# A change to a kernel

A Trainium2 kernel in Tile. Each change is traced through the code before it is run; then its result is given, and at the end why.

## The inputs

From the reference program:

~~~python
D_MODEL = 1024
BATCH = 1
SEQ = 1024
DEPTH = 1
MLA_HEADS = 8
MLA_Q_LORA = 256
MLA_KV_LORA = 128
MLA_NOPE = 64
MLA_ROPE = 32
MLA_V = 64
ROPE_THETA = 10000.0
Q_BLOCK = 128
GDN_HEADS = 4
GDN_DK = 128
GDN_DV = 128
GDN_CONV = 5
GDN_CHUNK = 64
D_FF = 4 * D_MODEL
EPS = 1e-6
MLA_WIDTH = MLA_HEADS * MLA_V
GDN_QK = GDN_HEADS * GDN_DK
GDN_WIDTH = GDN_HEADS * GDN_DV
GDN_QKV = 2 * GDN_QK + GDN_WIDTH
IN_SPLITS = (MLA_Q_LORA, MLA_KV_LORA, MLA_ROPE, GDN_QKV,
             GDN_HEADS, GDN_HEADS, GDN_HEADS, GDN_HEADS,
             GDN_WIDTH, D_MODEL, D_MODEL)
D_IN = (MLA_Q_LORA + MLA_KV_LORA + MLA_ROPE + GDN_QKV + 4 * GDN_HEADS
        + GDN_WIDTH + 2 * D_MODEL)
kernel_name = "hybrid_mla_gdn_gated_merge_encoder"
_drawn_inputs = setup_inputs
def setup_inputs(seed: int = 0) -> dict:
    key = jax.random.key(seed)
    ks = jax.random.split(key, 24)
    f32 = jnp.float32
    def nrm(k, shape, fan_in):
        return jax.random.normal(k, shape, f32) * (fan_in ** -0.5)
    def gain(k, shape):
        return 1.0 + 0.01 * jax.random.normal(k, shape, f32)
    x = jax.random.normal(ks[0], (BATCH, SEQ, D_MODEL), f32)
    offset = jax.random.randint(ks[1], (BATCH, 1), 0, 1024, dtype=jnp.int32)
    positions = (jnp.arange(SEQ, dtype=jnp.int32)[None, :] + offset).astype(jnp.int32)
    a_f = jax.random.uniform(ks[10], (DEPTH, GDN_HEADS), f32, 1.0, 16.0)
    a_b = jax.random.uniform(ks[11], (DEPTH, GDN_HEADS), f32, 1.0, 16.0)
    dt_f = jnp.exp(jax.random.uniform(ks[12], (DEPTH, GDN_HEADS), f32, math.log(1e-3), math.log(1e-1)))
    dt_b = jnp.exp(jax.random.uniform(ks[13], (DEPTH, GDN_HEADS), f32, math.log(1e-3), math.log(1e-1)))
    return {
        "x": x,
        "positions": positions,
        "norm1_w": gain(ks[2], (DEPTH, D_MODEL)),
        "w_in": nrm(ks[3], (DEPTH, D_MODEL, D_IN), D_MODEL),
        "q_norm_w": gain(ks[4], (DEPTH, MLA_Q_LORA)),
        "w_uq": nrm(ks[5], (DEPTH, MLA_Q_LORA, MLA_HEADS * (MLA_NOPE + MLA_ROPE)), MLA_Q_LORA),
        "kv_norm_w": gain(ks[6], (DEPTH, MLA_KV_LORA)),
        "w_ukv": nrm(ks[7], (DEPTH, MLA_KV_LORA, MLA_HEADS * (MLA_NOPE + MLA_V)), MLA_KV_LORA),
        "conv_w": nrm(ks[8], (DEPTH, GDN_CONV, GDN_QKV), GDN_CONV),
        "a_log_f": jnp.log(a_f),
        "dt_bias_f": dt_f + jnp.log(-jnp.expm1(-dt_f)),
        "a_log_b": jnp.log(a_b),
        "dt_bias_b": dt_b + jnp.log(-jnp.expm1(-dt_b)),
        "gdn_norm_w": gain(ks[9], (DEPTH, GDN_DV)),
        "w_proj_a": nrm(ks[14], (DEPTH, MLA_WIDTH, D_MODEL), MLA_WIDTH),
        "w_proj_b": nrm(ks[15], (DEPTH, GDN_WIDTH, D_MODEL), GDN_WIDTH),
        "w_out": nrm(ks[16], (DEPTH, D_MODEL, D_MODEL), D_MODEL),
        "norm2_w": gain(ks[17], (DEPTH, D_MODEL)),
        "w_ff1": nrm(ks[18], (DEPTH, D_MODEL, D_FF), D_MODEL),
        "w_ff2": nrm(ks[19], (DEPTH, D_FF, D_MODEL), D_FF),
        "final_norm_w": gain(ks[20], (D_MODEL,)),
    }
def setup_inputs(seed=0):
    import zlib
    import numpy as np
    out = dict(_drawn_inputs(seed))
    spreads = {}
    factors = {'norm1_w': 8.0,
     'q_norm_w': 29.255,
     'kv_norm_w': 32.392,
     'a_log_b': 4.549,
     'gdn_norm_w': 38.088,
     'norm2_w': 37.686,
     'final_norm_w': 35.236}
    for name, (base, spread) in spreads.items():
        noise = np.random.default_rng([zlib.crc32(name.encode()), seed]).standard_normal(out[name].shape)
        drawn = base * np.exp(spread * noise) if base else spread * noise
        out[name] = __import__('jax').numpy.asarray(drawn.astype(out[name].dtype))
    for name, factor in factors.items():
        out[name] = (out[name] * factor).astype(out[name].dtype)
    return out
~~~

## The kernel

This version passes the check below. Parts that the changes do not touch are left out, as marked.

~~~python
import math
from contextlib import ExitStack
import numpy as np
import concourse.bass as bass
import concourse.tile as tile
from concourse import mybir
from concourse._compat import with_exitstack
from concourse.masks import make_identity
F32 = mybir.dt.float32
F32R = mybir.dt.float32r
I32 = mybir.dt.int32
AF = mybir.ActivationFunctionType
ALU = mybir.AluOpType
AX = mybir.AxisListType
PSUM = bass.MemoryType.PSUM
DRAM = bass.MemoryType.DRAM
D = 1024
S = 1024
DFF = 4096
NH = 8
H = 4
C = 128
N = S // C
EPS = 1e-6
SCALE = 1.0 / math.sqrt(96.0)
GMIN = -120.0
MAGIC = 12582912.0
HALF = 512
ORDER = "kkkmrvGGklGtvSvvGsciiSigiigcSSgiQigQQiiQgQgQigQgiQqgigoggiKVKVViKgigogigzzqggzqKqzggV"
PIECES = tuple((i, i + 256) for i in range(0, S, 256))
K0 = 6
LEAD, LAG = 3, 2
VS, VS2 = (3, 4), (0, 1)
HQ = 0
NP = (4, 4, 4, 4, 3, 3, 2, 0)
NUNIT = 32
NFILL = 5
class Mem:
    def __init__(self, pool, tag, n):
        self.pool, self.tag, self.n = pool, tag, n
        self.live, self.k, self.peak = 0, 0, 0
    def alloc(self, r=False):
        self.live += 1
        self.k += 1
        self.peak = max(self.peak, self.live)
        assert self.live <= self.n, "no room"
        t = self.pool.tile([128, 1024], F32R if r else F32, tag=self.tag,
                           name=f"{self.tag}{self.k}", bufs=self.n)
        return Buf(self, t, r)
    def pair(self):
        return self.alloc(True), self.alloc(True)
class Buf:
    def __init__(self, mem, t, r):
        self.mem = mem
        self.r = t if r else None
        self.ap = t.bitcast(F32) if r else t
    def free(self):
        self.mem.live -= 1
def bc(ap, n):
    return ap.unsqueeze(2).to_broadcast([ap.shape[0], ap.shape[1], n])
def bcm(ap, n):
    return ap.unsqueeze(1).to_broadcast([ap.shape[0], n, ap.shape[1]])
@with_exitstack
def block_kernel(ctx: ExitStack, tc: tile.TileContext, xT, pos, cpar, gpar, w_in, w_uq, w_ukv,
                 w_proj, w_out, w_ff1, w_ff2, out):
    nc = tc.nc
    V, G, A, T = nc.vector, nc.gpsimd, nc.scalar, nc.tensor
    cp = ctx.enter_context(tc.tile_pool(name="cp", bufs=1))
    wp = ctx.enter_context(tc.tile_pool(name="wp", bufs=1))
    psA = ctx.enter_context(tc.tile_pool(name="psA", bufs=2, space=PSUM))
    psB = ctx.enter_context(tc.tile_pool(name="psB", bufs=4, space=PSUM))
    dr = ctx.enter_context(tc.tile_pool(name="dr", bufs=1, space=DRAM))
    up = ctx.enter_context(tc.tile_pool(name="up", bufs=1))
    mem, fill = Mem(up, "u", NUNIT), Mem(up, "f", NFILL)
    bp = ctx.enter_context(tc.tile_pool(name="bp", bufs=1))
    sp = ctx.enter_context(tc.tile_pool(name="sp", bufs=1))
    def big(name):
        return bp.tile([128, 4096], F32, tag="b", name=name)
    def pa(name):
        return psA.tile([128, 1024], F32, tag="A", name=name)
    def pb(name):
        return psB.tile([128, 512], F32, tag="B", name=name)
    ident = cp.tile([128, 128], F32, name="ident")
    make_identity(nc, ident)
    ones = cp.tile([128, 128], F32, name="ones")
    V.memset(ones, 1.0)
    par = cp.tile([128, cpar.shape[1]], F32, name="par")
    nc.sync.dma_start(par, cpar)
    gp = cp.tile([64, 2], F32, name="gp")
    nc.sync.dma_start(gp, gpar)
    N1, N2, NF, QN, KVN, GN, CW, FREQ, PHI = 0, 8, 16, 24, 26, 27, 28, 88, 89
    def pcol(i):
        return par[:, i:i + 1]
    eps_t = cp.tile([128, 4], F32, name="eps_t")
    V.memset(eps_t[:, 0:1], EPS)
    V.memset(eps_t[:, 1:2], 128.0 * EPS * EPS)
    V.memset(eps_t[:, 2:3], 1.0)
    def wtile(src, name):
        raw = wp.tile([128, 1024], F32, tag="wraw", name=f"{name}_r", bufs=3)
        nc.sync.dma_start(raw, src)
        hi = wp.tile([128, 1024], F32R, tag="whi", name=f"{name}_h", bufs=2)
        A.copy(hi, raw)
        lo = wp.tile([128, 1024], F32R, tag="wlo", name=f"{name}_l", bufs=2)
        V.tensor_tensor(lo, raw, hi.bitcast(F32), ALU.subtract)
        return hi, lo
    HS = [slice(0, HALF), slice(HALF, 2 * HALF)]
    def mm_pass(ps, w, x, start, stop):
        for sl in HS:
            T.matmul(ps[:, sl], w, x[:, sl], start=start, stop=stop)
    def mm3(ps, w, k0, xs):
        n = len(xs)
        for k, x in enumerate(xs):
            wk = w[0][:, (k0 + k) * 128:(k0 + k + 1) * 128]
            mm_pass(ps, wk, x[0].r, k == 0, False)
            mm_pass(ps, wk, x[1].r, False, False)
        for k, x in enumerate(xs):
            mm_pass(ps, w[1][:, (k0 + k) * 128:(k0 + k + 1) * 128], x[0].r, False, k == n - 1)
    def split(h, l, src, eng=V):
        A.copy(h.r, src)
        eng.tensor_tensor(l.r, src, h.ap, ALU.subtract)
    nosync = mybir.DependencyInfo(mybir.DependencyClass.NoSync, mybir.DependencyReason.DATA)
    def ln_exp_table(after):
        pre = A.preload_act_table_set("natural_log_exp_and_others")
        tc.add_manual_dep(pre.ins, after.ins.name, nosync, reason="table")
        def before(ins):
            tc.add_manual_dep(ins.ins, pre.ins.name, nosync, reason="table")
        return before
    def rsqrt(dst, ps, scale, eps, m, t, after=None):
        before = ln_exp_table(after) if after is not None else lambda ins: None
        before(A.activation(dst, ps, AF.Ln, bias=eps, scale=scale))
        A.activation(dst, dst, AF.Exp, scale=-0.5)
        A.activation(t, dst, AF.Square)
        A.activation(m, ps, AF.Identity, bias=eps, scale=scale)
        V.scalar_tensor_tensor(t, t, -0.5, m, ALU.mult, ALU.mult)
        V.scalar_tensor_tensor(dst, t, 1.5, dst, ALU.add, ALU.mult)
    cnt = [0]
    def half(name):
        cnt[0] += 1
        return sp.tile([128, 512], F32, tag="s", name=f"{name}{cnt[0]}", bufs=4)
    def rsqrt_bc(dst, ps, scale, eps, after=None):
        for i, sl in enumerate(HS):
            rsqrt(dst.ap[:, sl], ps[:, sl], scale, eps, half("m"), half("t"),
                  None if i else after)
    w0, xt = [], []
    nw = par[:, N1:N1 + 8]
    for k in range(8):
        if k < 2:
            raw = wp.tile([128, 1024], F32, tag="wraw", name=f"wi{k}_r", bufs=3)
            w0.append(raw)
            w3, src = (x.rearrange("p (k c) -> p k c", k=8) for x in (raw, w_in[k]))
            parts = (slice(0, 2), slice(2, 8))
            nc.sync.dma_start(w3[:, parts[0]], src[:, parts[0]])
        xt.append(mem.alloc())
        nc.sync.dma_start(xt[k].ap, xT[k * 128:(k + 1) * 128, :])
        if k < 2:
            nc.sync.dma_start(w3[:, parts[1]], src[:, parts[1]])
            for ks in parts:
                V.tensor_tensor(w3[:, ks], w3[:, ks], bc(nw[:, ks], 128), ALU.mult)
    pz = [pa("ps_z0"), pa("ps_z1")]
    for i, k in [(i, k) for k in range(K0) for i in range(2)] + \
            [(i, k) for i in range(2) for k in range(K0, 8)]:
        mm_pass(pz[i], w0[i][:, k * 128:(k + 1) * 128], xt[k].ap, k == 0, k == 7)
    psn = [pb("ps_n1a"), pb("ps_n1b")]
    acc = fill.alloc()
    for k in range(8):
        sq = acc if k == 0 else fill.alloc()
        last = A.activation(sq.ap, xt[k].ap, AF.Square)
# ... lines 168 to 176 left out
    r1 = fill.alloc()
# ... lines 178 to 182 left out
    for ps, z in zip(pz, zb):
# ... lines 184 to 192 left out
    def z_tile(i):
        if i < 2:
            return zb[i]
        w = wtile(w_in[i], f"wi{i}")
        ps = pa(f"ps_z{i}")
        mm3(ps, w, 0, xs)
        return ps
    def conv_tile(dst, i, ch, slow=False):
        z = z_tile(i)
        if slow:
# ... lines 203 to 206 left out
        A.activation(dst, z, AF.Copy, scale=pcol(c + 2))
# ... lines 208 to 216 left out
    kn = cp.tile([128, 32], F32, name="kn")
    d_ks = dr.tile([H, 128, 1024], F32, name="d_ks")
    d_vs = dr.tile([H, 128, 1024], F32, name="d_vs")
    kn_last, vl, vT, qT, Gv, OFv, ZF, ZB, tabs, wts = [], [], {}, {}, {}, {}, [], [], [], {}
    late = [None]
    def stack(src, h, dram):
        t = fill.alloc()
        for q in range(2):
            pst = pb(f"ps_st{h}_{q}")
            for n in range(4):
                o = (q * 4 + n) * C
                T.transpose(pst[:, n * C:(n + 1) * C], src.ap[:, o:o + C], ident)
            A.copy(t.ap[:, HS[q]], pst)
        A.dma_start(dram[h], t.ap)
        return t
    def s_k(h):
        conv_tile(kT[h].ap, h, 4 + h)
        t = stack(kT[h], h, d_ks)
        for n in range(N):
            ins = A.activation(t.ap[:, n * C:(n + 1) * C], t.ap[:, n * C:(n + 1) * C], AF.Square,
                               accum_out=kn[:, h * N + n:h * N + n + 1])
        t.free()
        kn_last[:] = [ins]
        if h == 1:
            r1.free()
            for t in xt:
                t.free()
    zm, d_misc = [], dr.tile([16, 1024], F32, name="d_misc")
    def s_m(_):
        ps = z_tile(4)
        zm.append(mem.alloc())
        A.copy(zm[0].ap, ps)
        G.dma_start(d_misc, zm[0].ap[0:16, :])
    (i_gc, i_be, i_r, i_kd, i_cw, i_br, i_a, i_b, i_c, i_s0, i_s1, i_s2) = range(12)
    sm = cp.tile([64, 4], F32, name="sm")
    rk = cp.tile([128, 64], F32, name="rk")
    rt = cp.tile([128, 64], F32, name="rt")
    st = cp.tile([128, 6, 64], F32, name="st")
    dg = cp.tile([64, 64], F32, name="dg")
    egl = cp.tile([128, 64], F32, name="egl")
    d_vl = dr.tile([4, 64, 128], F32, name="d_vl")
    sv = cp.tile([128, 3, 64], F32, name="sv")
    lo32, hi32, rev = slice(0, 32), slice(32, 64), slice(None, None, -1)
    def L(i, p=slice(0, 64), c=slice(None)):
        t = vl[i // 8]
        return t.ap.rearrange("p (q c) -> p q c", q=8)[p, i % 8, c]
# ... lines 263 to 267 left out
        ta, tb, tcc, hor = L(i_a), L(i_b), L(i_c), L(i_s0)
        V.tensor_scalar(ta, ta, gp[:, 0:1], None, ALU.add)
        V.scalar_tensor_tensor(tb, ta, -1.0, ta, ALU.mult, ALU.max)
        A.activation(tb, tb, AF.Exp, scale=-1.0)
# ... lines 272 to 295 left out
        A.activation(kd, gc, AF.Exp, scale=-1.0, bias=sm[:, 1:2])
# ... lines 297 to 321 left out
    d_rt = dr.tile([2, 128, 1024], F32, name="d_rt")
# ... lines 323 to 355 left out
    d_g = dr.tile([H, N, 2, 64, 64], F32, name="d_g")
    SYs = []
    def s_G(h):
        t = mem.alloc()
        for q in range(2):
            psg = pb(f"ps_g{h}_{q}")
            for n in range(4):
                kc = kT[h].ap[:, (q * 4 + n) * C:(q * 4 + n + 1) * C]
                T.matmul(psg[:, n * C:(n + 1) * C], kc, kc, start=True, stop=True)
            A.copy(t.ap[:, HS[q]], psg)
        Gv[h] = t.ap.rearrange("p (n c) -> p n c", n=N)
        for f in range(2):
            G.dma_start(d_g[h, :, f].rearrange("n a b -> a n b"),
                        Gv[h][f * 64:(f + 1) * 64, :, f * 64:(f + 1) * 64])
    def s_s(_):
        SY = big("SY")
# ... lines 372 to 389 left out
    d_kr = dr.tile([64, 1024], F32, name="d_kr")
    def s_t(_):
        krs = mem.alloc()
        G.tensor_tensor(zm[0].ap[q64], zm[0].ap[q64], ang[0].ap[q64], ALU.mult)
        A.copy(krs.ap[64:96, :], zm[0].ap[96:128, :])
        A.copy(krs.ap[96:128, :], zm[0].ap[64:96, :])
        G.tensor_tensor(krs.ap[q64], krs.ap[q64], zm[0].ap[q64], ALU.add)
        A.dma_start(d_kr, krs.ap[q64])
        for t in (ang[0], krs, zm[0]):
            t.free()
    def s_v(h):
        vT[h] = mem.alloc()
        conv_tile(vT[h].ap, 5 + h, 8 + h, slow=True)
    def s_S(h):
        stack(vT[h], h, d_vs).free()
        vT[h].free()
    d_x = dr.tile([128, 64, 64], F32, name="d_x")
# ... lines 407 to 421 left out
    d_z = dr.tile([20, 128, 1024], F32, name="d_z")
    def s_g(i):
        ps = z_tile(16 + i)
        t = fill.alloc()
        late[0] = A.activation(t.ap, ps, AF.Silu if i < 4 else AF.Sigmoid)
        A.dma_start(d_z[i], t.ap)
        t.free()
    d_q = dr.tile([NH, 128, 1024], F32, name="d_q")
    d_k = dr.tile([NH // 2, 128, 1024], F32, name="d_k")
    d_v = dr.tile([8, 128, 512], F32, name="d_v")
# ... lines 432 to 439 left out
        ps = pa(name)
# ... lines 441 to 456 left out
    def s_c(i):
        if i == 0:
            lat[0] = lora_norm(9, 2, 256, QN, "ps_cq")
        else:
            lat[1] = lora_norm(11, 1, 128, KVN, "ps_ck")[0]
# ... lines 462 to 477 left out
    def s_K(h):
        if h == 0:
            wts["k"] = wtile(w_ukv, "wkv")
        psk = pa(f"ps_kk{h}")
        mm3(psk, wts["k"], h, [lat[1]])
        t = fill.alloc()
        A.copy(t.ap, psk)
        A.dma_start(d_k[h], t.ap)
        t.free()
    def s_V(i):
        for kb in (2 * i, 2 * i + 1):
            ks = slice(kb * 128, (kb + 1) * 128)
            psv = pb(f"ps_vv{kb}")
            for j, (a, b) in enumerate(((0, 0), (0, 1), (1, 0))):
                T.matmul(psv, lat[1][a].r[:, ks], wts["k"][b][:, 512:1024], start=j == 0, stop=j == 2)
            t = half("v")
            A.copy(t, psv)
            A.dma_start(d_v[kb], t)
        if i == 3:
            for t in lat[1]:
                t.free()
# ... lines 499 to 503 left out
        for p0, b0, j0 in ((64, i * 16, 0), (0, 32 + i * 16, 64)):
# ... lines 505 to 517 left out
    lo, hi = slice(0, 64), slice(64, 128)
# ... lines 519 to 567 left out
    def s_q(h):
        qT[h] = mem.alloc()
        late[0] = conv_tile(qT[h].ap, 12 + h, h, slow=True)
# ... lines 571 to 573 left out
    seen = dict.fromkeys(steps, 0)
# ... lines 575 to 577 left out
    last = late[0]
# ... lines 579 to 581 left out
    KST, VST = [mem.alloc() for _ in range(H)], [mem.alloc() for _ in range(H)]
# ... lines 583 to 585 left out
    def nh(lst, n, h):
        return lst[h].ap[:, n * C:(n + 1) * C]
    KQ = []
# ... lines 589 to 601 left out
    OT = [mem.alloc().ap for _ in range(H)]
    state = [None, None]
    hsl = [slice(h * 128, (h + 1) * 128) for h in range(H)]
    prep = {}
# ... lines 606 to 611 left out
        src = d_gc.rearrange("(d h n) c -> d n h c", d=2, h=H)[d, n]
# ... lines 613 to 616 left out
        G.affine_select(out=arv, in_=arv, pattern=[[0, H], [sg, C]], base=0,
                        channel_multiplier=-sg, compare_op=ALU.is_ge, fill=-1e6)
# ... lines 619 to 627 left out
        prep[step, d] = t0, ar, qs
    def st_k(c):
        step, d, n, cs, cols = c["key"]
        c["t1"] = mem.alloc()
        c["R"], c["vn"] = c["t1"].ap[:, 0:512], c["t1"].ap[:, 512:1024]
        if step:
            pk = pb(f"ps_k{d}_{n}")
            for h in range(H):
                T.matmul(pk[:, hsl[h]], kT[h].ap[:, cs], state[d][:, hsl[h]], start=True, stop=True)
            for h in range(H):
                V.scalar_tensor_tensor(c["R"][:, hsl[h]], pk[:, hsl[h]],
                                       st[:, i_cw, cols[h]:cols[h] + 1], nh(VST, n, h),
                                       ALU.mult, ALU.add)
# ... lines 641 to 703 left out
    def attn_scores(h, qb):
        (qh, ql), (kh, kl) = qk[h]
        qsl = slice(qb * 128, (qb + 1) * 128)
        pss = pa(f"ps_s{h}_{qb}")
        for i, (a, b) in enumerate(((qh, kh), (qh, kl), (ql, kh))):
            for sl in HS:
                T.matmul(pss[:, sl], a.r[:, qsl], b.r[:, sl], start=i == 0, stop=i == 2)
        with tc.high_priority(30):
            sx = sp.tile([128, 2], F32, tag="sx", name=f"sx{h}_{qb}", bufs=6)
            V.tensor_reduce(sx[:, 0:1], pss, AX.X, ALU.max, negate=True)
            P = mem.alloc()
            A.activation(P.ap, pss, AF.Exp, bias=sx[:, 0:1], accum_out=sx[:, 1:2])
# ... lines 716 to 718 left out
        if qb == N - 1:
            for p in qk.pop(h):
                for t in p:
                    t.free()
    def attn_transpose(h, qb):
        qp, qq = divmod(qb, 2)
        if qq == 0:
            PTs[h, qp] = [mem.pair() for _ in range(2)]
        P = Ps.pop((h, qb))
        for kg in range(2):
            pt = pb(f"ps_pt{h}_{qb}_{kg}")
            for k in range(4):
                ko = (kg * 4 + k) * 128
# ... lines 732 to 734 left out
            hv, hf_, lv = (x.rearrange("p (k c) -> p k c", k=4)[:, :, qq * 128:(qq + 1) * 128]
                           for x in (hh.r, hh.ap, ll.r))
            A.copy(hv, p3)
            V.tensor_tensor(lv, p3, hf_, ALU.subtract)
        P.free()
    def attn_out(h, qp):
        nope, rope = slice(0, 64), slice(64, 128)
        if h % 2:
            nope, rope = rope, nope
        PT = PTs.pop((h, qp))
        pso = pb(f"ps_pv{h}_{qp}")
        for kg in range(2):
            for k in range(4):
                kb = kg * 4 + k
                for i in range(2):
                    T.matmul(pso[:, 0:256], VC[kb].r[:, h * 128:(h + 1) * 128],
                             PT[kg][i].r[:, k * 256:(k + 1) * 256],
                             start=kb == 0 and i == 0, stop=kb == 7 and i == 1)
            for t in PT[kg]:
                t.free()
        tmp = sp.tile([128, 256], F32, tag="so", name=f"so{h}_{qp}", bufs=2)
        A.copy(tmp[nope], pso[rope, 0:256])
        V.tensor_tensor(OA[h // 2][nope, qp * 256:(qp + 1) * 256], pso[nope, 0:256],
                        tmp[nope], ALU.add)
    d_s = dr.tile([H, 128, 1024], F32, name="d_s")
    def spill_q():
        for h in range(H):
            A.activation(qT[h].ap, qT[h].ap, AF.Square, scale=128.0 * math.sqrt(EPS))
            nc.sync.dma_start(d_s[h], qT[h].ap)
            qT[h].free()
    VC = []
    spare = (("whi", 2), ("wlo", 2), ("wraw", 3))
    def load_v(i):
        raw = wp.tile([128, 1024], F32, tag="wraw", name=f"vr{i}", bufs=3)
        nc.sync.dma_start(raw.rearrange("p (b c) -> p b c", b=2),
                          d_v[2 * i:2 * i + 2].rearrange("b p c -> p b c"))
        for kb in (2 * i, 2 * i + 1):
            if kb < 3:
                t = wp.tile([128, 1024], F32R, tag=spare[kb][0], name=f"vc{kb}", bufs=spare[kb][1])
                t = Buf(mem, t, True)
            else:
                t = mem.alloc(True)
            VC.append(t)
            p4 = raw[:, (kb % 2) * 512:(kb % 2 + 1) * 512].rearrange("p (e t v) -> p e t v", t=2, v=64)
            v5, f5 = (x.rearrange("p (e t c) -> p e t c", t=2, c=128) for x in (t.r, t.ap))
            for t, eng in ((0, G), (1, V)):
                hs, ls = slice(t * 64, t * 64 + 64), slice(64 - t * 64, 128 - t * 64)
                A.copy(v5[:, :, t, hs], p4[:, :, t, :])
                eng.tensor_tensor(v5[:, :, t, ls], p4[:, :, t, :], f5[:, :, t, hs], ALU.subtract)
    before = ln_exp_table(last)
    for d in range(2):
        scan_prep(0, d)
    for step in range(N):
# ... lines 788 to 791 left out
        for d in range(2):
            n = step if d == 0 else N - 1 - step
            cc.append({"key": (step, d, n, slice(n * C, (n + 1) * C),
                               [d * 32 + h * N + n for h in range(H)])})
        for i, f in enumerate((st_k, st_v, st_s, st_o)):
            for c in cc:
                f(c)
            if i == 1 and step + 1 < N:
                for d in range(2):
                    scan_prep(step + 1, d)
            if i == 3 and step in VS:
                load_v(VS.index(step))
            if i == 3 and step + 2 == N:
                for t in KQ[1:3]:
                    t.free()
                for _ in load_head(0):
                    pass
            if i == 1 and step + 1 == N:
                for qb in range(LEAD):
                    attn_scores(0, qb)
# ... lines 812 to 815 left out
    def delta_norm(h):
        o = OT[h]
        t1, r = fill.alloc(), fill.alloc()
        nc.sync.dma_start(t1.ap, d_s[h])
        A.activation(r.ap, o, AF.Square)
        V.tensor_tensor(t1.ap, t1.ap, r.ap, ALU.add)
        yield
        ps = [pb(f"ps_on{h}{i}") for i in range(2)]
        for i, sl in enumerate(HS):
            T.matmul(ps[i], ones, t1.ap[:, sl], start=True, stop=True)
        yield
        for i, sl in enumerate(HS):
            rsqrt(r.ap[:, sl], ps[i], 1.0 / 128.0, eps_t[:, 1:2], half("m"), half("t"))
            yield
        nc.sync.dma_start(t1.ap, d_z[h])
# ... lines 831 to 839 left out
    OA = [OAb[:, i * 1024:(i + 1) * 1024] for i in range(4)]
    items = [(h, qb) for h in range(NH) for qb in range(N)]
    heads = [load_head(1)]
    oab = []
    def split_oa():
        for i in range(2):
            oab.append(mem.pair())
            for sl in HS:
                split_part(i, sl, G)
                yield
    def split_part(i, sl, eng=V):
        a, b = oab[i]
        A.copy(a.r[:, sl], OA[i][:, sl])
        eng.tensor_tensor(b.r[:, sl], OA[i][:, sl], a.ap[:, sl], ALU.subtract)
    for i in range(len(items) + LAG):
        if i + LEAD < len(items):
            h, qb = items[i + LEAD]
            attn_scores(h, qb)
            if qb == HQ and h:
                heads.append(load_head(h + 1) if h + 1 < NH else split_oa())
            if (h, qb) == (NH - 1, 6):
                wp0 = wtile(w_proj[0], "wp0")
        if i in VS2:
            load_v(2 + VS2.index(i))
        if i < len(items):
            attn_transpose(*items[i])
        if i >= LAG and items[i - LAG][1] % 2:
            h, qb = items[i - LAG]
            attn_out(h, qb // 2)
            if h == NH - 1:
                if qb == 5:
                    for src in OA[2:]:
                        oab.append(mem.pair())
                    split_part(2, slice(0, 1024))
                    split_part(3, slice(0, 768))
                elif qb == 7:
                    split_part(3, slice(768, 1024))
        if heads and next(heads[0], heads) is heads:
            heads.pop(0)
    assert not heads
    for t in VC[3:]:
        t.free()
    norms = [p for h in range(H) for p in [delta_norm(h)] * 6]
    part, mg = [], []
    for i in range(2):
        for m in range(8):
            if m % 2 == 0:
                w = wtile(w_proj[i * 4 + m // 2], f"wp{i}_{m}") if i + m else wp0
            sg = fill.alloc()
            nc.sync.dma_start(sg.ap, d_z[4 + i * 8 + m])
            ps = pa(f"ps_p{m}_{i}")
            mm3(ps, w, m % 2 * 4, oab[i * 4:i * 4 + 4])
            if i == 0:
                part.append(mem.alloc())
                with tc.high_priority(200):
                    V.tensor_tensor(part[m].ap, ps, sg.ap, ALU.mult)
                for p in norms[:NP[m]]:
                    next(p, None)
                del norms[:NP[m]]
            else:
                with tc.high_priority(200):
                    V.tensor_tensor(sg.ap, ps, sg.ap, ALU.mult)
                V.tensor_tensor(sg.ap, sg.ap, part[m].ap, ALU.add)
                part[m].free()
                mg.append(mem.pair())
                split(*mg[m], sg.ap)
            sg.free()
        for a, b in oab[i * 4:i * 4 + 4]:
            a.free()
            b.free()
    YB = big("YB")
    Y = [YB[:, i * 1024:(i + 1) * 1024] for i in range(4)] + [fill.alloc().ap for _ in range(4)]
    x2 = []
    xsq = fill.alloc()
    for m in range(8):
        w = wtile(w_out[m], f"wo{m}")
        nc.sync.dma_start(Y[m], xT[m * 128:(m + 1) * 128, :])
        ps = pa(f"ps_w{m}")
        mm3(ps, w, 0, mg)
        V.tensor_tensor(Y[m], ps, Y[m], ALU.add)
        for hf in range(2):
            sl = slice(hf * HALF, (hf + 1) * HALF)
            if m == 0:
                A.activation(xsq.ap[:, sl], Y[m][:, sl], AF.Square)
            else:
                sq = half("q")
                A.activation(sq, Y[m][:, sl], AF.Square)
                V.tensor_tensor(xsq.ap[:, sl], xsq.ap[:, sl], sq, ALU.add)
        a, b = mem.pair()
        A.activation(a.r, Y[m], AF.Copy, scale=pcol(N2 + m))
        V.scalar_tensor_tensor(b.r, Y[m], pcol(N2 + m), a.ap, ALU.mult, ALU.subtract)
        x2.append((a, b))
    for a, b in mg:
        a.free()
        b.free()
    r2 = xsq
    def norm2():
        for sl in HS:
            ps = pb("ps_n2")
            T.matmul(ps, ones, xsq.ap[:, sl], start=True, stop=True)
            rsqrt(r2.ap[:, sl], ps, 1.0 / D, eps_t[:, 0:1], half("m"), half("t"))
    NG = 8
    us = {}
    def ff1(g):
        us[g] = []
        for i in range(4):
            f = g * 4 + i
            w = wtile(w_ff1[f], f"w1_{f}")
            ps = pa(f"ps_f{f}")
            mm3(ps, w, 0, x2)
            if f == 0:
                norm2()
            a, b = mem.pair()
            for hf in range(2):
                sl = slice(hf * HALF, (hf + 1) * HALF)
                t = half("t")
                V.scalar_tensor_tensor(t, ps[:, sl], 0.0, r2.ap[:, sl], ALU.max, ALU.mult)
                A.activation(a.r[:, sl], t, AF.Square)
                V.tensor_tensor(t, t, t, ALU.mult)
                V.tensor_tensor(b.r[:, sl], t, a.ap[:, sl], ALU.subtract)
            us[g].append((a, b))
    def ff2(g):
        for mp in range(4):
            w = wtile(w_ff2[g * 4 + mp], f"w2_{g}_{mp}")
            for mm in range(2):
                m = mp * 2 + mm
                ps = pa(f"ps_y{g}_{m}")
                mm3(ps, w, mm * 4, us[g])
                V.tensor_tensor(Y[m], ps, Y[m], ALU.add)
        for a, b in us[g]:
            a.free()
            b.free()
    for g in range(NG):
        ff1(g)
        if g:
            ff2(g - 1)
    for a, b in x2:
        a.free()
        b.free()
    r2.free()
    w2 = []
    for mp in range(4):
        raw = wp.tile([128, 1024], F32, tag="wraw", name=f"w2_{NG - 1}_{mp}r", bufs=3)
        nc.sync.dma_start(raw, w_ff2[(NG - 1) * 4 + mp])
        a, b = mem.pair()
        split(a, b, raw)
        w2.append((a.r, b.r))
    xsq, r3 = mem.alloc(), mem.alloc()
    def finish(sl, n):
        ps = pb(f"ps_n3{n}")
        T.matmul(ps[:, 0:n], ones, xsq.ap[:, sl], start=True, stop=True)
        rsqrt(r3.ap[:, sl], ps[:, 0:n], 1.0 / D, eps_t[:, 0:1], half("m")[:, 0:n], half("t")[:, 0:n])
        for m in range(8):
            if m % 2 == 0:
                yield
            V.scalar_tensor_tensor(Y[m][:, sl], Y[m][:, sl], pcol(NF + m), r3.ap[:, sl],
                                   ALU.mult, ALU.mult)
            nc.sync.dma_start(out[m * 128:(m + 1) * 128, sl], Y[m][:, sl])
    rest = iter(())
    for t0, t1 in PIECES:
        sl, n = slice(t0, t1), t1 - t0
        for m in range(8):
            wh, wl = w2[m // 2]
            ps = pb(f"ps_y{m}_{t0}")
            for j, (w, i) in enumerate(((wh, 0), (wh, 1), (wl, 0))):
                for k in range(4):
                    o = ((m % 2) * 4 + k) * 128
                    x = us[NG - 1][k][i].r
                    T.matmul(ps[:, 0:n], w[:, o:o + 128], x[:, sl], start=j + k == 0,
                             stop=j == 2 and k == 3)
            V.tensor_tensor(Y[m][:, sl], ps[:, 0:n], Y[m][:, sl], ALU.add)
            if m == 0:
                A.activation(xsq.ap[:, sl], Y[m][:, sl], AF.Square)
            else:
                sq = half("q")
                A.activation(sq[:, 0:n], Y[m][:, sl], AF.Square)
                (G if m < 6 else V).tensor_tensor(xsq.ap[:, sl], xsq.ap[:, sl], sq[:, 0:n], ALU.add)
            if m > 1:
                next(rest, None)
        rest = finish(sl, n)
    for _ in rest:
        pass
def _blocks(w, kt=8):
    k, m = w.shape
    return np.ascontiguousarray(w.reshape(k // 128, 128, m // 128, 128).transpose(2, 1, 0, 3)
                                .reshape(m // 128, 128, k))
def _layout(i):
    f = np.float32
    a = {}
    a["xT"] = np.ascontiguousarray(np.asarray(i["x"])[0].T)
    a["pos"] = np.ascontiguousarray(np.asarray(i["positions"])[0])
    j = np.arange(0, 32, 2, dtype=f)
    inv = (f(1.0) / np.power(f(10000.0), j / f(32.0))).astype(f)
    cpar = np.zeros((128, 92), f)
    cpar[:, 0:8] = np.asarray(i["norm1_w"])[0].reshape(8, 128).T
    cpar[:, 8:16] = np.asarray(i["norm2_w"])[0].reshape(8, 128).T
    cpar[:, 16:24] = np.asarray(i["final_norm_w"]).reshape(8, 128).T
    cpar[:, 24:26] = np.asarray(i["q_norm_w"])[0].reshape(2, 128).T
    cpar[:, 26] = np.asarray(i["kv_norm_w"])[0]
    cpar[:, 27] = np.asarray(i["gdn_norm_w"])[0]
    cpar[:, 28:88] = np.asarray(i["conv_w"])[0].T.reshape(12, 128, 5).transpose(1, 0, 2).reshape(128, 60)
    cpar[64:128, 88] = np.tile(inv, 4)
    cpar[64:96, 89] = math.pi / 2
    cpar[96:112, 89] = math.pi
    a["cpar"] = cpar
    gpar = np.empty((64, 2), f)
    for c, (n0, n1) in enumerate((("dt_bias_f", "dt_bias_b"), ("a_log_f", "a_log_b"))):
        gpar[:, c] = np.repeat(np.concatenate([np.asarray(i[n0])[0], np.asarray(i[n1])[0]]), N)
    a["gpar"] = gpar
    w = np.asarray(i["w_in"])[0]
    misc = np.zeros((D, 128), f)
    misc[:, 0:16] = w[:, 1952:1968]
    misc[:, 64:96] = w[:, 384:416]
    misc[:, 96:112] = w[:, 400:416]
    misc[:, 112:128] = w[:, 384:400]
    a["w_in"] = _blocks(np.concatenate(
        [w[:, 928:1440], misc, w[:, 1440:1952], w[:, 0:384], w[:, 416:928], w[:, 1968:4528]], 1))
    uq = np.asarray(i["w_uq"])[0]
    cols = []
    for h in range(NH):
        o = uq[:, h * 96:(h + 1) * 96]
        nope, r1, r2 = o[:, 0:64], o[:, 64:80], o[:, 80:96]
        cols += [r1, r2, r2, r1, nope] if h % 2 else [nope, r1, r2, r2, r1]
    a["w_uq"] = np.ascontiguousarray(_blocks(np.concatenate(cols, 1)).reshape(2, 4, 128, 256)
                                     .transpose(0, 2, 1, 3).reshape(2, 128, 1024))
    ukv = np.asarray(i["w_ukv"])[0].reshape(128, NH, 2, 64)
    a["w_ukv"] = np.ascontiguousarray(ukv.transpose(0, 2, 1, 3).reshape(128, 1024))
    wp = [_blocks(np.asarray(i[n])[0]).reshape(4, 2, 128, 512) for n in ("w_proj_a", "w_proj_b")]
    a["w_proj"] = np.concatenate(wp).transpose(0, 2, 1, 3).reshape(8, 128, 1024)
    a["w_out"] = _blocks(np.asarray(i["w_out"])[0])
    a["w_ff1"] = _blocks(np.asarray(i["w_ff1"])[0])
    f2 = np.asarray(i["w_ff2"])[0].reshape(8, 4, 128, 4, 2, 128)
    a["w_ff2"] = np.ascontiguousarray(f2.transpose(0, 3, 2, 4, 1, 5).reshape(32, 128, 1024))
    return {k: np.ascontiguousarray(v) for k, v in a.items()}
_ORDER = ["xT", "pos", "cpar", "gpar", "w_in", "w_uq", "w_ukv", "w_proj", "w_out", "w_ff1", "w_ff2"]
def kernel(**inputs):
    import concourse.bacc as bacc
    from concourse.bass_utils import run_bass_kernel_spmd
    arrays = _layout(inputs)
    nc = bacc.Bacc("TRN2", target_bir_lowering=False, num_devices=1)
    args = [nc.dram_tensor(n, arrays[n].shape, mybir.dt.from_np(arrays[n].dtype),
                           kind="ExternalInput").ap() for n in _ORDER]
    out = nc.dram_tensor("outT", (D, S), F32, kind="ExternalOutput").ap()
    with tile.TileContext(nc) as tc:
        block_kernel(tc, *args, out)
    r = run_bass_kernel_spmd(nc, [arrays], core_ids=[0])
    return np.ascontiguousarray(r.results[0]["outT"].T)[None]
~~~

## The check

Each version is built for the chip and then run in the instruction-level simulator with its race detector on. The run must end, and the outputs must be finite and agree with the reference within bounds. A version can fail by a data race, a semaphore race, a deadlock, NaN or inf, wrong values, a read of memory that it has not written, or a refusal by the build. The simulator fills memory that was never written with NaN and refuses most reads of bytes that still belong to an earlier tile. Tile gives a tile its slot at its first write; tiles of one tag take their slots in the order in which the code first writes them, while other ready work may be reordered; a deadlock over slots is found when the kernel is built. The race detector takes semaphore waits and drains, with what follows from them, as order. Queue order serves between TensorE's matmuls and transposes, except in the row-tile case below; on another engine it does not order a compute instruction's write after an earlier compute instruction's read, whatever the distance. It also counts as data races, when nothing orders them, two engines on one PSUM bank and 32-partition quadrant, reads included; two matmuls from different row tiles of one tiling mode into one bank and quadrant; and two Pool instructions in which different Q7 cores both read or both write the same 16 partitions, the cores being counted from each operand's start partition. A wait on an engine's compute instruction covers its earlier compute instructions. Most reads of SBUF or PSUM bytes last written under another tensor's name are refused, padding included.

## Change 1, to the kernel above

~~~diff
--- before.py
+++ after.py
@@ -62,7 +62,7 @@
     return ap.unsqueeze(1).to_broadcast([ap.shape[0], n, ap.shape[1]])
 @with_exitstack
 def block_kernel(ctx: ExitStack, tc: tile.TileContext, xT, pos, cpar, gpar, w_in, w_uq, w_ukv,
-                 w_proj, w_out, w_ff1, w_ff2, out):
+                 w_proj, w_out, w_ff1, w_ff2, w_ff2t, out):
     nc = tc.nc
     V, G, A, T = nc.vector, nc.gpsimd, nc.scalar, nc.tensor
     cp = ctx.enter_context(tc.tile_pool(name="cp", bufs=1))
@@ -98,9 +98,9 @@
     def wtile(src, name):
         raw = wp.tile([128, 1024], F32, tag="wraw", name=f"{name}_r", bufs=3)
         nc.sync.dma_start(raw, src)
-        hi = wp.tile([128, 1024], F32R, tag="whi", name=f"{name}_h", bufs=2)
+        hi = wp.tile([128, 1024], F32R, tag="ws", name=f"{name}_h", bufs=4)
         A.copy(hi, raw)
-        lo = wp.tile([128, 1024], F32R, tag="wlo", name=f"{name}_l", bufs=2)
+        lo = wp.tile([128, 1024], F32R, tag="ws", name=f"{name}_l", bufs=4)
         V.tensor_tensor(lo, raw, hi.bitcast(F32), ALU.subtract)
         return hi, lo
     HS = [slice(0, HALF), slice(HALF, 2 * HALF)]
@@ -763,7 +763,7 @@
             nc.sync.dma_start(d_s[h], qT[h].ap)
             qT[h].free()
     VC = []
-    spare = (("whi", 2), ("wlo", 2), ("wraw", 3))
+    spare = (("ws", 4), ("ws", 4), ("wraw", 3))
     def load_v(i):
         raw = wp.tile([128, 1024], F32, tag="wraw", name=f"vr{i}", bufs=3)
         nc.sync.dma_start(raw.rearrange("p (b c) -> p b c", b=2),
@@ -909,8 +909,38 @@
             b.free()
     YB = big("YB")
     Y = [YB[:, i * 1024:(i + 1) * 1024] for i in range(4)] + [fill.alloc().ap for _ in range(4)]
-    x2 = []
+    LT, RT = HS
+    XT = [[None] * 8 for _ in range(4)]
     xsq = fill.alloc()
+    def operand(src, scale=None):
+        t = mem.alloc(True)
+        if scale is None:
+            A.copy(t.r[:, LT], src)
+            V.tensor_tensor(t.r[:, RT], src, t.ap[:, LT], ALU.subtract)
+        else:
+            A.activation(t.r[:, LT], src, AF.Copy, scale=scale)
+            V.scalar_tensor_tensor(t.r[:, RT], src, scale, t.ap[:, LT], ALU.mult, ALU.subtract)
+        return t
+    t1s = {}
+    def x_even(j):
+        y, n = Y[2 * j], pcol(N2 + 2 * j)
+        XT[j][1] = operand(y[:, LT], n)
+        t1s[j] = half("t1")
+        V.tensor_tensor(t1s[j], y[:, RT], y[:, LT], ALU.subtract)
+        A.activation(t1s[j], t1s[j], AF.Copy, scale=n)
+        XT[j][5] = operand(t1s[j])
+    def x_odd(j):
+        y0, y1, n0, n1 = Y[2 * j], Y[2 * j + 1], pcol(N2 + 2 * j), pcol(N2 + 2 * j + 1)
+        XT[j][2] = operand(y1[:, LT], n1)
+        XT[j][3] = operand(y1[:, RT], n1)
+        t2, t3 = t1s.pop(j), half("t3")
+        V.scalar_tensor_tensor(t2, y1[:, RT], n1, t2, ALU.mult, ALU.subtract)
+        XT[j][6] = operand(t2)
+        A.activation(t3, y0[:, RT], AF.Copy, scale=n0)
+        V.scalar_tensor_tensor(t3, y1[:, RT], n1, t3, ALU.mult, ALU.subtract)
+        XT[j][7] = operand(t3)
+        V.scalar_tensor_tensor(t2, y1[:, LT], n1, t2, ALU.mult, ALU.subtract)
+        XT[j][4] = operand(t2)
     for m in range(8):
         w = wtile(w_out[m], f"wo{m}")
         nc.sync.dma_start(Y[m], xT[m * 128:(m + 1) * 128, :])
@@ -925,62 +955,233 @@
                 sq = half("q")
                 A.activation(sq, Y[m][:, sl], AF.Square)
                 V.tensor_tensor(xsq.ap[:, sl], xsq.ap[:, sl], sq, ALU.add)
-        a, b = mem.pair()
-        A.activation(a.r, Y[m], AF.Copy, scale=pcol(N2 + m))
-        V.scalar_tensor_tensor(b.r, Y[m], pcol(N2 + m), a.ap, ALU.mult, ALU.subtract)
-        x2.append((a, b))
+        if m < 4:
+            (x_odd if m % 2 else x_even)(m // 2)
     for a, b in mg:
         a.free()
         b.free()
+    x_even(2)
+    x_even(3)
+    x_odd(2)
+    x_odd(3)
     r2 = xsq
     def norm2():
         for sl in HS:
             ps = pb("ps_n2")
             T.matmul(ps, ones, xsq.ap[:, sl], start=True, stop=True)
             rsqrt(r2.ap[:, sl], ps, 1.0 / D, eps_t[:, 0:1], half("m"), half("t"))
-    NG = 8
-    us = {}
-    def ff1(g):
-        us[g] = []
-        for i in range(4):
-            f = g * 4 + i
-            w = wtile(w_ff1[f], f"w1_{f}")
-            ps = pa(f"ps_f{f}")
-            mm3(ps, w, 0, x2)
-            if f == 0:
-                norm2()
-            a, b = mem.pair()
-            for hf in range(2):
-                sl = slice(hf * HALF, (hf + 1) * HALF)
-                t = half("t")
-                V.scalar_tensor_tensor(t, ps[:, sl], 0.0, r2.ap[:, sl], ALU.max, ALU.mult)
-                A.activation(a.r[:, sl], t, AF.Square)
-                V.tensor_tensor(t, t, t, ALU.mult)
-                V.tensor_tensor(b.r[:, sl], t, a.ap[:, sl], ALU.subtract)
-            us[g].append((a, b))
-    def ff2(g):
-        for mp in range(4):
-            w = wtile(w_ff2[g * 4 + mp], f"w2_{g}_{mp}")
-            for mm in range(2):
-                m = mp * 2 + mm
-                ps = pa(f"ps_y{g}_{m}")
-                mm3(ps, w, mm * 4, us[g])
-                V.tensor_tensor(Y[m], ps, Y[m], ALU.add)
-        for a, b in us[g]:
-            a.free()
-            b.free()
-    for g in range(NG):
-        ff1(g)
-        if g:
-            ff2(g - 1)
-    for a, b in x2:
-        a.free()
-        b.free()
+    BANK = {1: 0, 6: 0, 7: 0, 4: 0, 5: 1, 3: 1, 2: 2}
+    FIRST, FINAL = (1, 5, 2), (4, 3, 2)
+    USUAL, EARLY = (1, 2, 6, 5, 7, 3, 4), (1, 5, 2, 3, 6, 7, 4)
+    class Visit:
+        def __init__(self, name, order, raw, xops, done):
+            self.name, self.order, self.raw, self.xops, self.done = name, order, raw, xops, done
+            self.g = len(xops)
+            self.n = self.g * 128
+            self.r = self.sums = self.banks = None
+            self.w = {}
+        def load(self):
+            self.r = []
+            for i in range(2):
+                t = wp.tile([128, 2, self.n], F32, tag="wraw", name=f"{self.name}_r{i}", bufs=3)
+                nc.sync.dma_start(t, self.raw[i])
+                self.r.append(t)
+        def blocks(self):
+            (a11, a21), (a12, a22) = [(t[:, 0], t[:, 1]) for t in self.r]
+            s3, s2, s1, s4 = (half(f"s{i}")[:, 0:self.n] for i in (3, 2, 1, 4))
+            G.tensor_tensor(s3, a11, a21, ALU.subtract)
+            G.tensor_tensor(s2, a22, s3, ALU.subtract)
+            G.tensor_tensor(s1, a21, a22, ALU.add)
+            G.tensor_tensor(s4, a12, s2, ALU.subtract)
+            self.sums = {1: a11, 2: a12, 3: s4, 4: a22, 5: s1, 6: s2, 7: s3}
+        def prep(self, i):
+            if self.sums is None:
+                self.blocks()
+            t = wp.tile([128, 2, self.n], F32R, tag="ws", name=f"{self.name}_w{i}", bufs=4)
+            src = self.sums[i]
+            A.copy(t[:, 0], src)
+            V.tensor_tensor(t[:, 1], src, t[:, 0].bitcast(F32), ALU.subtract)
+            self.w[i] = t
+        def product(self, i):
+            if self.banks is None:
+                p = pa(f"ps_a{self.name}")
+                self.banks = [p[:, LT], p[:, RT], pb(f"ps_d{self.name}")]
+            w, ps = self.w.pop(i), self.banks[BANK[i]]
+            n = 0
+            for a, b in ((0, 0), (0, 1), (1, 0)):
+                for k in range(self.g):
+                    T.matmul(ps, w[:, a, k * 128:(k + 1) * 128], self.xops[k][i].r[:, HS[b]],
+                             start=n == 0 and i in FIRST, stop=n == 3 * self.g - 1,
+                             skip_group_check=True)
+                    n += 1
+            self.done(i, ps)
+    def run(visits, each=lambda: None):
+        seq = [(v, i) for v in visits for i in v.order]
+        ahead = 3
+        for n in range(-ahead, len(seq)):
+            if n + ahead < len(seq):
+                v, i = seq[n + ahead]
+                if i == v.order[0]:
+                    q = visits.index(v)
+                    if v.r is None:
+                        v.load()
+                    if q + 1 < len(visits):
+                        nxt = visits[q + 1]
+                if i == v.order[3] and visits.index(v) + 1 < len(visits):
+                    visits[visits.index(v) + 1].load()
+                v.prep(i)
+            if n >= 0:
+                v, i = seq[n]
+                each(v, i)
+                v.product(i)
+    NP1 = 16
+    d_u = dr.tile([NP1, 2, 128, 1024], F32, name="d_u")
+    def ff1_done(j):
+        sa, sb, ua, ub = (mem.alloc() for _ in range(4))
+        s = {1: sa.ap[:, LT], 6: sa.ap[:, RT], 7: sb.ap[:, LT], 5: sb.ap[:, RT]}
+        u = {2: ua.ap[:, LT], 3: ua.ap[:, RT], 4: ub.ap[:, LT], 5: ub.ap[:, RT]}
+        seen = set()
+        def act(t, src, half_):
+            V.scalar_tensor_tensor(t, src, 0.0, r2.ap[:, half_], ALU.max, ALU.mult)
+            A.activation(t, t, AF.Square)
+        def done(i, ps):
+            seen.add(i)
+            if i in s:
+                A.copy(s[i], ps)
+            if i == 2:
+                V.tensor_tensor(u[2], s[1], ps, ALU.add)
+                act(u[2], u[2], LT)
+            if i == 3:
+                V.tensor_tensor(u[3], s[6], ps, ALU.add)
+                act(u[3], u[3], RT)
+            if i == 4:
+                act(u[4], ps, LT)
+            if i in (5, 7) and {5, 7} <= seen:
+                V.tensor_tensor(u[5], s[7], s[5], ALU.add)
+                act(u[5], u[5], RT)
+            if {2, 3} <= seen and i in (2, 3):
+                A.dma_start(d_u[j, 0], ua.ap)
+            if len(seen) == 7:
+                A.dma_start(d_u[j, 1], ub.ap)
+                for t in (sa, sb, ua, ub):
+                    t.free()
+        return done
+    state1 = [False]
+    def each1(v, i):
+        if v.name == "f0" and i == v.order[1] and not state1[0]:
+            state1[0] = True
+            norm2()
+    class Lazy:
+        def __init__(self, make):
+            self.make, self.f = make, None
+        def __call__(self, i, ps):
+            if self.f is None:
+                self.f = self.make()
+            self.f(i, ps)
+    run([Visit(f"f{j}", USUAL if j else EARLY, [w_ff1[j, q].rearrange("p (a c) -> p a c", a=2) for q in range(2)],
+               XT, Lazy(lambda j=j: ff1_done(j))) for j in range(NP1)], each1)
+    for xt_ in XT:
+        for t in xt_[1:]:
+            t.free()
     r2.free()
+    NP2 = 14
+    UT = {}
+    def u_prep(j):
+        r0, r1, ta, tb = (mem.alloc() for _ in range(4))
+        nc.sync.dma_start(r0.ap, d_u[j, 0])
+        nc.sync.dma_start(r1.ap, d_u[j, 1])
+        b11, b12, b21, b22 = r0.ap[:, LT], r0.ap[:, RT], r1.ap[:, LT], r1.ap[:, RT]
+        t1, t2, t3, t4 = ta.ap[:, LT], ta.ap[:, RT], tb.ap[:, LT], tb.ap[:, RT]
+        UT[j] = [None] * 8
+        G.tensor_tensor(t1, b12, b11, ALU.subtract)
+        G.tensor_tensor(t2, b22, t1, ALU.subtract)
+        G.tensor_tensor(t3, b22, b12, ALU.subtract)
+        G.tensor_tensor(t4, b21, t2, ALU.subtract)
+        for i, src in ((1, b11), (2, b21), (6, t2), (5, t1), (7, t3), (3, b22), (4, t4)):
+            UT[j][i] = operand(src)
+            yield
+        for t in (r0, r1, ta, tb):
+            t.free()
+    PLAN = [(0, 0, 0, 0), (0, 1, 0, 0), (1, 2, 0, 1), (1, 3, 0, 1), (2, 0, 1, 2)]
+    left = {0: 3, 1: 1, 2: 2, 3: 2}
+    for j in range(3, NP2 - 2):
+        for m in {0: (1,), 1: (2, 3), 2: (0,)}[j % 3]:
+            PLAN.append((j, m, left[m], j))
+            left[m] = j + 1
+    for m in range(4):
+        if m in (0, 1) and left[m] < NP2 - 2:
+            PLAN.append((NP2 - 3, m, left[m], NP2 - 3))
+            left[m] = NP2 - 2
+    for m in range(4):
+        PLAN.append((NP2 - 1, m, left[m], NP2 - 1))
+    def ff2_done(m):
+        y0, y1 = Y[2 * m], Y[2 * m + 1]
+        to = {1: (y0, LT), 2: (y0, LT), 6: (y0, RT), 5: (y1, RT), 7: (y1, RT), 3: (y0, RT),
+              4: (y1, LT)}
+        def done(i, ps):
+            y, sl = to[i]
+            V.tensor_tensor(y[:, sl], ps, y[:, sl], ALU.add)
+        return done
+    uses = {}
+    for q, (_, m, j0, j1) in enumerate(PLAN):
+        for j in range(j0, j1 + 1):
+            uses[j] = q
+    preps, nextj = [], [0]
+    def need(j):
+        while nextj[0] <= j or preps:
+            if not preps:
+                preps.append(u_prep(nextj[0]))
+                nextj[0] += 1
+            if next(preps[0], preps) is preps:
+                preps.pop()
+    class Pairs:
+        def __init__(self, j0, j1):
+            self.j = range(j0, j1 + 1)
+        def __len__(self):
+            return len(self.j)
+        def __getitem__(self, k):
+            return UT[self.j[k]]
+    LIVE = 4
+    cur = [None]
+    freed = set()
+    def each2(v, i):
+        q = v.q
+        if i == v.order[0]:
+            if q:
+                for j in [j for j, last in uses.items() if last < q and j not in freed]:
+                    freed.add(j)
+                    for t in UT[j][1:]:
+                        t.free()
+            need(PLAN[q][0])
+        if not preps and nextj[0] < NP2 and nextj[0] - len(freed) < LIVE:
+            preps.append(u_prep(nextj[0]))
+            nextj[0] += 1
+        for _ in range(2):
+            if preps and next(preps[0], preps) is preps:
+                preps.pop()
+    vs = []
+    for q, (_, m, j0, j1) in enumerate(PLAN):
+        src = w_ff2[m].rearrange("p (a c) -> p a c", a=4)[:, :, j0 * 128:(j1 + 1) * 128]
+        v = Visit(f"y{q}", USUAL, [src[:, 0:2], src[:, 2:4]], Pairs(j0, j1), ff2_done(m))
+        v.q = q
+        vs.append(v)
+    run(vs, each2)
+    for j in UT:
+        if j not in freed:
+            for t in UT[j][1:]:
+                t.free()
+    ul = []
+    for f in range(4):
+        raw = mem.alloc()
+        nc.sync.dma_start(raw.ap, d_u[NP2 + f // 2, f % 2])
+        a, b = mem.pair()
+        split(a, b, raw.ap)
+        raw.free()
+        ul.append((a, b))
     w2 = []
     for mp in range(4):
-        raw = wp.tile([128, 1024], F32, tag="wraw", name=f"w2_{NG - 1}_{mp}r", bufs=3)
-        nc.sync.dma_start(raw, w_ff2[(NG - 1) * 4 + mp])
+        raw = wp.tile([128, 1024], F32, tag="wraw", name=f"w2_{mp}r", bufs=3)
+        nc.sync.dma_start(raw, w_ff2t[mp])
         a, b = mem.pair()
         split(a, b, raw)
         w2.append((a.r, b.r))
@@ -1004,7 +1205,7 @@
             for j, (w, i) in enumerate(((wh, 0), (wh, 1), (wl, 0))):
                 for k in range(4):
                     o = ((m % 2) * 4 + k) * 128
-                    x = us[NG - 1][k][i].r
+                    x = ul[k][i].r
                     T.matmul(ps[:, 0:n], w[:, o:o + 128], x[:, sl], start=j + k == 0,
                              stop=j == 2 and k == 3)
             V.tensor_tensor(Y[m][:, sl], ps[:, 0:n], Y[m][:, sl], ALU.add)
@@ -1067,11 +1268,14 @@
     wp = [_blocks(np.asarray(i[n])[0]).reshape(4, 2, 128, 512) for n in ("w_proj_a", "w_proj_b")]
     a["w_proj"] = np.concatenate(wp).transpose(0, 2, 1, 3).reshape(8, 128, 1024)
     a["w_out"] = _blocks(np.asarray(i["w_out"])[0])
-    a["w_ff1"] = _blocks(np.asarray(i["w_ff1"])[0])
-    f2 = np.asarray(i["w_ff2"])[0].reshape(8, 4, 128, 4, 2, 128)
-    a["w_ff2"] = np.ascontiguousarray(f2.transpose(0, 3, 2, 4, 1, 5).reshape(32, 128, 1024))
+    f1 = np.asarray(i["w_ff1"])[0].reshape(4, 2, 128, 16, 2, 128)
+    a["w_ff1"] = f1.transpose(3, 1, 2, 4, 0, 5).reshape(16, 2, 128, 1024)
+    f2 = np.asarray(i["w_ff2"])[0]
+    a["w_ff2"] = f2.reshape(16, 2, 128, 4, 2, 128).transpose(3, 2, 1, 4, 0, 5).reshape(4, 128, 8192)
+    f2 = f2[3584:].reshape(4, 128, 4, 2, 128)
+    a["w_ff2t"] = f2.transpose(2, 1, 3, 0, 4).reshape(4, 128, 1024)
     return {k: np.ascontiguousarray(v) for k, v in a.items()}
-_ORDER = ["xT", "pos", "cpar", "gpar", "w_in", "w_uq", "w_ukv", "w_proj", "w_out", "w_ff1", "w_ff2"]
+_ORDER = ["xT", "pos", "cpar", "gpar", "w_in", "w_uq", "w_ukv", "w_proj", "w_out", "w_ff1", "w_ff2", "w_ff2t"]
 def kernel(**inputs):
     import concourse.bacc as bacc
     from concourse.bass_utils import run_bass_kernel_spmd
~~~

### Trace

**1. Hunks in order.**
- The `block_kernel` signature gains `w_ff2t`.
- `wtile` puts `hi` and `lo` on one tag `ws` with bufs 4, replacing `whi` and `wlo` with 2 each. `spare` in `load_v` follows.
- `x2` pairs become `XT[4][1..7]`, built by `operand`, `x_even` and `x_odd` in `mem` tiles and `s` halves.
- `ff1` and `ff2` become seven-product block multiplications: `Visit`, `run`, `BANK`, `FIRST`, `EARLY`/`USUAL`. They use two banks of an `A` tile and one `B` tile.
- `ff1_done` keeps partial sums in `sa`, `sb` and results in `ua`, `ub`, then stores to DRAM `d_u`.
- `u_prep`, `PLAN`, `need` and `each2` handle the second matrix. The tail uses `ul` and `w_ff2t`.
- The host layout of `w_ff1`, `w_ff2` and `w_ff2t` changes, and `_ORDER` grows.

**2. The algebra.** `blocks` gives s3=a11-a21, s2=a22-s3=a21+a22-a11, s1=a21+a22 and s4=a12-s2. The operand side gives t1=b12-b11, t2=b22-t1, t3=b22-b12 and t4=b21-t2. Bank 0 then holds P1, P1+P6, then +P7, then +P4. The last is C21, with t4 carrying the opposite sign to suit an addition. Bank 1 holds P5, then P5+P3. C11=P1+P2, C12=(P1+P6)+(P5+P3) and C22=(P1+P6+P7)+P5. These are the correct formulas.

**3. PSUM starts.** `start=n == 0 and i in FIRST` starts 1, 5 and 2, each the first product of its bank in both orders. Products 6, 7, 4 and 3 accumulate on set bits, since the three groups lie in different banks. This agrees with the Trainium skill's "PSUM" page, where `first_mm` clears bits over one bank only. Each `A.copy(s[i], ps)` reads a bank that the next product of that bank writes, and Tile serializes the two. Closed.

**4. Room in `mem` for the first matrix.** During `w_out`, `mg` holds 16 and `XT[0..1]` adds 14, giving 30. After `mg` is freed, `XT` is 28. `Lazy` defers `ff1_done`, so only 4 more are live, giving 32 = `NUNIT`. The four are freed when `len(seen) == 7`, before the next visit's first `done`. Closed. `fill` holds 4 Y tiles and `xsq`, which is 5 = `NFILL`.

**5. Room in `mem` for the second matrix.** `PLAN` is (0,0,0,0), (0,1,0,0), (1,2,0,1), (1,3,0,1), (2,0,1,2), (3,1,1,3), (4,2,2,4), (4,3,2,4), (5,0,3,5), … (11,0,9,11), (11,1,10,11). It ends with four entries at j=13, spanning 12–13, 12–13, 11–13 and 11–13. The largest span is 3, so n ≤ 384. A prep starts only if `nextj[0] - len(freed) < LIVE`, so at most three sets are complete (21), plus 7 operands and 4 temporaries, giving 32. At (3,1), sets 1, 2 and 3 are live while 4 is prepared: 32. At (11,1), sets 10, 11 and 12 are live while 13 is prepared: 32. Each m covers 0..13 exactly once; m=1 has 0, 1–3, 4–6, 7–9, 10–11, 12–13. Closed.

**6. Could slots deadlock?** `blocks` takes all four `s` halves. On f0, `norm2` is emitted at n=1, after preps 1, 5, 2, 3 and 6. That leaves only s3 awaiting prep 7, and prep 7 needs a `ws` slot freed by product 5, not by `norm2`. The scheduler may run it whenever it is ready. For `wraw` with 3 slots, a visit holds r0 and r1. The next visit's r1 needs r0 released, whose last readers are prep 1 and `blocks`, both already emitted. No cycle appears.

**7. The FF1 epilogue in USUAL order, (1,2,6,5,7,3,4).** Trip 1 writes s[1]. Trip 2 reads s[1]. Trip 6 writes s[6], 5 writes s[5], and 7 writes s[7] and forms u[5]. Trip 3 reads s[6], already written, and 4 writes u[4]. Visits 1..15 are sound.

**8. The same epilogue in EARLY order.** Visit j=0 takes `USUAL if j else EARLY`, so the order is (1, 5, 2, 3, 6, 7, 4). Is every partial sum written before it is read?
- i=1: `A.copy(s[1], ps)` writes `sa[:, 0:512]`.
- i=5: s[5] is written to `sb[:, 512:1024]`. `{5, 7} <= seen` is false.
- i=2: u[2] = s[1] + P2, which is written.
- i=3: `V.tensor_tensor(u[3], s[6], ps, ALU.add)` reads `sa[:, 512:1024]`. The only writer of that range is `A.copy(s[6], ps)` when i is 6, which comes next in the order and has not been emitted.

The branch `if i == 3` has no test on `seen`, unlike the branch for u[5]. Tile derives dependencies from emitted order, so it treats the later copy as a write after this read and cannot move it earlier. At the read, the second half of `sa` has never been written under this tile's name. Its slot, one of 32 used repeatedly before, holds bytes of an earlier tile. The check refuses such a read.

**9. Would the value be right otherwise?** If stale bytes were let through, u[3] of pair 0 would lack P1+P6. `act(u[3], ...)` and `A.dma_start(d_u[j, 0], ua.ap)`, emitted at i=3, would send the wrong block on. The refusal comes first.

**10. Remaining places.** In `ff2_done`, running bank values are added to y0LT (P1, P2), y0RT (P1+P6, P5+P3), y1RT (U3, P5) and y1LT (U3+P4), which is correct in any order that keeps 6 before 7 before 4 and 5 before 3. The Pool operations in `blocks` and `u_prep` touch SBUF only. The tail covers rows 3584..4095 through `d_u[14]` and `d_u[15]`, matching `f2[3584:]`. Halves of `ws` are read through `bitcast(F32)` only after `A.copy` writes them. `s_Q`, `load_head` and other left-out parts may use weight tiles, and nothing is concluded about them.

**11. Weighing.** Spaces, banks and coverage close. The read of s[6] at product 3 of visit f0 is certain on every schedule, because the writer is emitted after the reader. The forecast is a refused read in `sa[:, 512:1024]`, holding another tile's data, before any wrong value could be compared.

Verdict before the run: it reads memory that it has not written, or goes out of bounds (chance of passing: 3 in 100).

### Result

The version read memory that it had not written, or went out of bounds.

~~~text
RuntimeError: Attempt to read data for sbuf tensor u397_8369 (id: 914) accessed memory that's potentially conflicting with
  - u361_7595 (line 47, id: 808)
~~~

## Trying a fix

Step 8 found this: `EARLY` runs product 3 before 6, so the unconditional `if i == 3` reads unwritten `s[6]`. That fits reader `u397_8369` (id 914), likely `sa`; `u361_7595` (line 47, id 808) holds the earlier bytes. A repair must wait for both products, the store included.

~~~diff
--- before.py
+++ after.py
@@ -1042,4 +1042,5 @@
         u = {2: ua.ap[:, LT], 3: ua.ap[:, RT], 4: ub.ap[:, LT], 5: ub.ap[:, RT]}
         seen = set()
+        held = {}
         def act(t, src, half_):
             V.scalar_tensor_tensor(t, src, 0.0, r2.ap[:, half_], ALU.max, ALU.mult)
@@ -1047,4 +1048,5 @@
         def done(i, ps):
             seen.add(i)
+            held[i] = ps
             if i in s:
                 A.copy(s[i], ps)
@@ -1052,6 +1054,6 @@
                 V.tensor_tensor(u[2], s[1], ps, ALU.add)
                 act(u[2], u[2], LT)
-            if i == 3:
-                V.tensor_tensor(u[3], s[6], ps, ALU.add)
+            if i in (3, 6) and {3, 6} <= seen:
+                V.tensor_tensor(u[3], s[6], held[3], ALU.add)
                 act(u[3], u[3], RT)
             if i == 4:
@@ -1060,5 +1062,5 @@
                 V.tensor_tensor(u[5], s[7], s[5], ALU.add)
                 act(u[5], u[5], RT)
-            if {2, 3} <= seen and i in (2, 3):
+            if {2, 3, 6} <= seen and i in (2, 3, 6):
                 A.dma_start(d_u[j, 0], ua.ap)
             if len(seen) == 7:
~~~

In visit f0 the addition now follows `A.copy(s[6], ps)`. Bank 1 still holds P5+P3, since product 6 uses bank 0; the store follows once, after `u[3]`. `USUAL` keeps its order. No tile is added, so the counts of 32 and 5 stand. The bank is read one product later, which Tile orders. What remains is a hidden fault in the untested second matrix or the rounding of the seven-product sums. Chance of passing: 86 in 100.

The patched version passed the check.

The run confirms the ordering repair in the simulator; the patched version was not run on a chip. The patch cures the fault: `u[3]` now waits for `s[6]`, and the store of `ua` for `u[3]`. `EARLY` and the rest of the change stay. What it gives up is small: in `f0` bank 1 is read for `u[3]` after product 6 instead of product 3. The printed code shows no other place to mend.

## Why change 1 failed

The deciding rule is the check's own: most reads of bytes that still belong to an earlier tile are refused, and this one is among them. Before the change the epilogue had no such partial sums. Each half `t` was written from `ps` and `r2` just before its readers, in one fixed order.

A chip would be harmed too (not run). By the code, stale bytes would replace P1+P6 in `u[3]`, be squared, and go to `d_u[0, 0]`, which the second multiplication reads.

The trace in hindsight. The forecast was right. Step 8 decided it by running `EARLY` against the writers of `s`, and step 7 rightly cleared the other 15 visits.

Step 5 is false in "A prep starts only if `nextj[0] - len(freed) < LIVE`". `need` also calls `u_prep(nextj[0])` with no such test, for example for set 0 at the first visit. Its peak of 32 survives: at (13, 0) `need` finds sets 11, 12 and 13. Step 5 also misplaces the preparation of set 4: set 0 is freed at the first product of (2, 0), so set 4 is prepared there, beside sets 1, 2 and 3, and at (3, 1) it is already complete. Four complete sets then stand together, which is 28 tiles with no temporaries.

Step 10 is too wide in "correct in any order that keeps 6 before 7 before 4 and 5 before 3". Product 1 must also come before 6, because its `start` opens bank 0. Both printed orders keep that.

The patched version settles the doubts about slots and room at the build, and the doubt about bank reuse for the simulator only. Step 11 left the verdict to the printed order of writer and reader, so the missing parts named in step 10 did not matter to it.

To carry over. When a special first iteration reorders products whose results are combined in a callback, run that order through every branch and check that each partial sum is written before its read, and each store comes after all its writers. A guard on one combination says nothing about its unguarded neighbour.
